# A change to a kernel

A Trainium2 kernel in raw Bass. Each change is traced through the code before it is run; then its result is given, and at the end why.

## The inputs

From the reference program:

~~~python
D_MODEL = 1024
BATCH = 1
SEQ = 512
DEPTH = 2
DEC_BATCH = 8
DEC_SEQ = 1
PAST_LEN = 256
PAGE_SIZE = 128
GROUP_W = D_MODEL // 4
HEAD_DIM = 64
N_HEADS_A = GROUP_W // HEAD_DIM
N_KV_HEADS = N_HEADS_A
N_IDX_HEADS = 8
IDX_DIM = 32
TOPK_MAX = 256
Q_BLOCK = 128
ROPE_THETA = 500000.0
B_W = GROUP_W
B_CONV = 3
C_W = GROUP_W
C_CONV = 31
D_HEAD_DIM = 64
D_HEADS = GROUP_W // D_HEAD_DIM
D_W = D_HEADS * D_HEAD_DIM
D_GROUPS = 2
D_STATE = 128
D_CONV = 4
D_XBC = D_W + 2 * D_GROUPS * D_STATE
SSD_CHUNK = 128
A_W = N_HEADS_A * HEAD_DIM
KV_W = N_KV_HEADS * HEAD_DIM
MIX_W = A_W + B_W + C_W + D_W
IN_SIZES = (A_W, KV_W, KV_W, N_IDX_HEADS * IDX_DIM, IDX_DIM, N_IDX_HEADS, B_W, B_W, B_W, 2 * C_W, D_W, D_XBC, D_HEADS)
IN_W = sum(IN_SIZES)
D_FF = -(-8 * D_MODEL // (3 * 256)) * 256
RMS_EPS = 1e-6
LN_EPS = 1e-5
kernel_name = 'hybrid_dsa_conv_ssd_decoder_step'
~~~

The reference program's inputs, by name, type and shape:

~~~text
x_prompt: float32 [1, 512, 1024]
x_sample: float32 [8, 1, 1024]
cache_k: float32 [2, 20, 128, 4, 64]
cache_v: float32 [2, 20, 128, 4, 64]
cache_kidx: float32 [2, 20, 128, 32]
page_table: int32 [8, 2]
state_bconv: float32 [2, 8, 2, 256]
state_cconv: float32 [2, 8, 30, 256]
state_dconv: float32 [2, 8, 3, 768]
state_ssm: float32 [2, 8, 4, 64, 128]
w_in: float32 [2, 1024, 3372]
w_out: float32 [2, 1024, 1024]
g_pre_mix: float32 [2, 1024]
g_post_mix: float32 [2, 1024]
g_pre_ffn: float32 [2, 1024]
g_post_ffn: float32 [2, 1024]
bconv_w: float32 [2, 3, 256]
cconv_w: float32 [2, 31, 256]
cconv_b: float32 [2, 256]
cln_g: float32 [2, 256]
cln_b: float32 [2, 256]
dconv_w: float32 [2, 4, 768]
dconv_b: float32 [2, 768]
dt_bias: float32 [2, 4]
a_log: float32 [2, 4]
d_skip: float32 [2, 4]
d_norm: float32 [2, 256]
ffn_gate: float32 [2, 1024, 2816]
ffn_up: float32 [2, 1024, 2816]
ffn_down: float32 [2, 2816, 1024]
~~~

## The kernel

This version passes the check below. Parts that the changes do not touch are left out, as marked.

~~~python
from contextlib import ExitStack
import numpy as np
import concourse.bass as bass
from concourse import mybir
F32 = mybir.dt.float32
F32R = mybir.dt.float32r
I32 = mybir.dt.int32
ALU = mybir.AluOpType
ACT = mybir.ActivationFunctionType
AX = mybir.AxisListType
P = 128
D_MODEL, SEQ, DEPTH, NS, PAST, PAGE = 1024, 512, 2, 8, 256, 128
HEADS, HD, IH, ID = 4, 64, 8, 32
TOPK_PROMPT, TOPK_SAMPLE = 128, 64
THETA = 500000.0
B_CONV, C_CONV, D_CONV = 3, 31, 4
D_FF = 2816
N_STATE = 128
W = 256
T = SEQ + NS
HALF = T // 2
KC = D_MODEL // P
FFC = D_FF // P
QT = SEQ // P
TOK_W = 4 * W + ID + IH
FEAT0 = TOK_W
DT0 = FEAT0 + 9 * W
RMS_EPS, LN_EPS = 1e-6, 1e-5
MASKED = -1e30
TAKEN = -3e38
SLOTS = 4
SLAB = KC * W
ROWS_A = [("g_pre_mix", 8), ("g_post_mix", 8), ("g_pre_ffn", 8), ("g_post_ffn", 8), ("bconv_w", 6),
          ("cconv_w", 62), ("cconv_b", 2), ("cln_g", 2), ("cln_b", 2), ("d_norm", 2)]
ROWS_B = [("dconv_w", 24), ("dconv_b", 6)]
AT = {}
# ... lines 37 to 40 left out
NA_ROWS, NB_ROWS = sum(n for _, n in ROWS_A), sum(n for _, n in ROWS_B)
CONST = {}
# ... lines 43 to 50 left out
N_CONST = _at
def shape_constants():
    c = np.zeros((P, N_CONST), np.float32)
    def put(name, v):
        a, n = CONST[name]
        c[:, a:a + n] = np.asarray(v, np.float32).reshape(P, n)
# ... lines 57 to 78 left out
def hybrid_decoder(nc, d, out):
# ... lines 80 to 83 left out
    def sb(name, shape, dt=F32):
        t = ctx.enter_context(nc.sbuf_tensor(name, shape, dt))
        address[name] = nc.sbuf_base - 4 * int(np.prod(shape[1:]))
        return t
    def over(name, under, at, shape, dt=F32R):
        return nc.alloc_sbuf_tensor_at(name, shape, dt, offset=address[under] + 4 * at)
    sems = []
    def sem(name):
        sems.append(ctx.enter_context(nc.semaphore(name)))
        return sems[-1]
    with ctx:
# ... lines 95 to 104 left out
        ya = sb("ya", [P, 2, T])
# ... lines 106 to 116 left out
        u_hi, u_lo = over("u_hi", "u", 0, [P, KC, T]), over("u_lo", "side", 0, [P, KC, T])
        hid_hi, hid_lo = over("hid_hi", "hid", 0, [P, FFC, T]), over("hid_lo", "arena", 0, [P, FFC, T])
        y_lo = [over(f"y_lo{k}", *(("hid", (12 + k) * T) if k < 6 else ("ya", (k - 6) * T)), [P, 1, T]) for k in range(KC)]
        m_lo = [over(f"m_lo{k}", *[("hid", (18 + k) * T), ("ya", (k - 4) * T), ("arena", 9888 + (k - 6) * T)][(k >= 4) + (k >= 6)],
                     [P, 1, T])[:, 0, :] for k in range(KC)]
        tw_hi = [over(f"tw_hi{i}", *at, [P, KC, W]) for i, at in enumerate((("ring", 2 * SLAB), ("hid", 2 * SLAB)))]
        tw_lo = [over(f"tw_lo{i}", *at, [P, KC, W]) for i, at in enumerate((("ring", 3 * SLAB), ("hid", 3 * SLAB)))]
        w_hi = [over(f"w_hi{i}", "ring", (4 + 2 * i) * KC * P, [P, KC, P]) for i in range(2)]
        w_lo = [over(f"w_lo{i}", "ring", (5 + 2 * i) * KC * P, [P, KC, P]) for i in range(2)]
        PS = ctx.enter_context(nc.psum_tensor("PS", [P, 8, 512], F32))
        def view(t, at, *dims):
            n = int(np.prod(dims))
            v = t[:, at:at + n]
            names = "abcd"[:len(dims)]
            if len(dims) == 1:
                return v
            return v.rearrange(f"p ({' '.join(names)}) -> p {' '.join(names)}",
                               **{k: m for k, m in zip(names[:-1], dims[:-1])})
        def const(name):
            a, n = CONST[name]
            return cst[:, a:a + n]
        def pcol(name, i):
            return par[:, 0, AT[name] + i:AT[name] + i + 1]
        ident, ones = const("ident"), const("ones")
        feat = view(hid, 0, 18, T)
        BX, GB, GC, GA, GG, ZG, XBC = 0, 2, 4, 6, 8, 10, 12
# ... lines 143 to 145 left out
        raw = [view(ring[:, i // 2, :], (i % 2) * KC * P, KC, P) for i in range(4)]
# ... lines 147 to 165 left out
        m_scaled = view(arena, 3744, KC, T)
        hid_gate, hid_f = ya, view(side, KC * T, 2, T)
        ffn_squares = view(side, 0, KC, T)
        OUT_PAIR = [0, 2, 3, 1]
# ... lines 170 to 206 left out
        def pair(i):
            return PS[:, 2 * i:2 * i + 2, 0:HALF]
        def bank(i):
            return PS[:, i, :]
        def halves(ap):
            return ap.rearrange("p (h n) -> p h n", h=2)
        def row(t, l):
            return t[bass.ds(l, 1)]
# ... lines 215 to 267 left out
            def _(act):
                for k in range(KC):
                    act.wait_ge(x_copied, k + 2)
                    act.activation(x_squares[:, k, :], x[:, k, :], ACT.Square).then_inc(x_squared, 1)
            @block.vector
            def _(dve):
                dve.wait_ge(x8_turned, 1)
                dve.tensor_copy(x[:, :, SEQ:T], view(PS[:, 7, :], 0, KC, NS)).then_inc(x_copied, 1)
                for c in range(KC):
                    dve.wait_ge(x_turned, c + 1)
                    dve.tensor_copy(x[:, c, 0:SEQ], bank(c)).then_inc(x_copied, 1)
                for l in range(DEPTH):
                    dve.wait_ge(params_turned, l + 1)
                    dve.tensor_copy(all_par[:, l, :], bank(2 + l)[:, 0:NA_ROWS + NB_ROWS]).then_inc(x_copied, 1)
                dve.wait_ge(x_copied, KC + 1 + DEPTH)
# ... lines 283 to 285 left out
        N_KV, N_STATES, N_TAILS, N_SSM = 6, 3, 6, 2
# ... lines 287 to 293 left out
        m_scaled_ready, m_hi_ready, m_lo_ready = sem("m_scaled_ready"), sem("m_hi_ready"), sem("m_lo_ready")
# ... lines 295 to 317 left out
        glu_act, gate_in, tails_turned, tails_ready = (sem("glu_act"), sem("gate_in"), sem("tails_turned"),
                                                       sem("tails_ready"))
        ssm_done = sem("ssm_done")
        cln_pe, cln_act, cln_dve = sem("cln_pe"), sem("cln_act"), sem("cln_dve")
        dn_pe, dn_act, dn_dve = sem("dn_pe"), sem("dn_act"), sem("dn_dve")
        b_done = sem("b_done")
        out_summed, out_ready = sem("out_summed"), sem("out_ready")
        raw_in = [sem(f"raw_in{i}") for i in range(4)]
        part_hi, part_lo = sem("part_hi"), sem("part_lo")
        u_scaled, u_hi_ready, u_lo_ready = sem("u_scaled"), sem("u_hi_ready"), sem("u_lo_ready")
        gate_summed, up_summed, gate_ready = sem("gate_summed"), sem("up_summed"), sem("gate_ready")
        hidden_made, hidden_hi, hidden_lo = sem("hidden_made"), sem("hidden_hi"), sem("hidden_lo")
        y_hi_ready, y_lo_ready = sem("y_hi_ready"), sem("y_lo_ready")
        down_part, down_ready = sem("down_part"), sem("down_ready")
        last_layer_sem = len(sems)
        FEAT_SLABS = [6, 7, 8, 4, 3, 5, 2, 0, 1]
        N_TOK = 5
        GU0 = KC
        DN0 = GU0 + 2 * FFC
        DOWN_PARTS = [(0, 6), (6, 6), (12, 5), (17, 5)]
        feat_tiles = []
        for s in FEAT_SLABS:
            for c in range(2):
                feat_tiles.append((s, c))
        FEAT_AT = {sc: i for i, sc in enumerate(feat_tiles)}
        def feat_count(*chunks):
            return 1 + max(FEAT_AT[(c // 2, c % 2)] for c in chunks)
        CONV_C_EARLY = 5
        STEPS = [(blk, h) for blk in range(QT) for h in range(HEADS)]
        IDX = [(blk, h) for blk in range(1, QT) for h in range(IH)]
        with nc.Fori(0, DEPTH) as layer:
            with nc.Block() as block:
                @block.sync
                def _(sp):
                    l = layer
                    def slab(n, w):
                        if n >= 2:
                            sp.wait_ge(slab_lo, n - 1)
                        sp.dma_start(slab_raw[n % 2][:, :, 0:w], cols("w_in", n * W, w)).then_inc(slab_in[n % 2], 16)
                    def cols(name, a, w):
                        return row(d[name], l).rearrange("o (k p) n -> p (o k) n", p=P)[:, :, a:a + w]
# ... lines 359 to 383 left out
                    for f, (s, c) in enumerate(feat_tiles):
                        if f < 4:
                            sp.wait_ge(slab_lo, 4 + f // 2)
                        else:
                            sp.wait_ge(tile_lo, f - 3)
                        sp.dma_start(raw[(f + 2) % 4], cols("w_in", FEAT0 + s * W + c * P, P)).then_inc(tile_in[(f + 2) % 4], 16)
                    for j in range(KC):
                        if j < 4:
                            sp.wait_ge(tile_lo, len(feat_tiles) - 3 + j)
                        else:
                            sp.wait_ge(part_lo, j - 3)
                        sp.dma_start(raw[j % 4], cols("w_out", j * P, P)).then_inc(raw_in[j % 4], 16)
                    def gate_up(j, col):
                        src = row(d["ffn_up" if j % 2 else "ffn_gate"], l)\
                            .rearrange("o (k p) n -> p (o k) n", p=P)[:, :, bass.ds(col, P)]
                        sp.dma_start(raw[j], src).then_inc(raw_in[j], 16)
                    with sp.Fori(0, FFC // 2) as i:
                        for j in range(4):
                            sp.wait_ge(part_lo, i * 4 + (GU0 + j - 3))
                            gate_up(j, i * (2 * P) + (j // 2) * P)
                    def down(q, col):
                        k, n = DOWN_PARTS[q]
                        src = row(d["ffn_down"], l).rearrange("o (k p) n -> p (o k) n", p=P)[:, k:k + n, bass.ds(col, P)]
                        sp.dma_start(raw[q][:, 0:n, :], src).then_inc(raw_in[q], 16)
                    with sp.Fori(0, KC) as m:
                        for q in range(4):
                            sp.wait_ge(part_lo, m * 4 + (DN0 + q - 3))
                            down(q, m * P)
                @block.tensor
                def _(pe):
                    def sum_squares(to, ready, first):
                        for k in range(KC):
                            pe.wait_ge(ready, first + k + 1)
                            for h in range(2):
                                last = pe.matmul(to[:, h, :], ones, squares[:, k, h * HALF:(h + 1) * HALF],
                                                 start=(k == 0), stop=(k == KC - 1))
                        last.then_inc(sums_ready, 1)
                    def sum_added(to, squares, n, ready, value):
                        for k, (s, v) in ((0, (added, n)), (KC - 1, (ready, value))):
                            pe.wait_ge(s, v)
                            for h in range(2):
                                last = pe.matmul(to[:, h, :], ones, squares[:, k, h * HALF:(h + 1) * HALF],
                                                 start=(k == 0), stop=(k > 0))
                        last.then_inc(sums_ready, 1)
                    chunks = lambda t, n=KC: [t[:, k, :] for k in range(n)]
                    def split_product(to, part, a_hi, a_lo, ks, first, last, base=0):
                        whi, wlo = w_hi[part % 2], w_lo[part % 2]
                        for k in ks:
                            begin, end = first and k == ks[0], last and k == ks[-1]
                            for w, a in ((whi, a_hi), (whi, a_lo), (wlo, a_hi)):
                                for h in range(2):
                                    ins = pe.matmul(to[:, h, :], w[:, k - base, :], a[k][:, h * HALF:(h + 1) * HALF],
                                                    start=(begin and w is whi and a is a_hi), stop=(end and w is wlo))
                        return ins
                    g = 0
                    for s in range(N_TOK):
# ... lines 440 to 460 left out
                        for t in range(QT + 1):
# ... lines 462 to 465 left out
                            for k in range(KC):
                                if s == 0 and t == 0:
                                    pe.wait_ge(m_lo_ready, k + 1)
                                u_k, lo_k = u_hi[:, k, t * P:t * P + m], m_lo[k][:, t * P:t * P + m]
                                pe.matmul(to, u_k, hi[:, k, :], start=(k == 0), stop=False)
# ... lines 471 to 486 left out
                    def feature_tile():
                        i = feat_i[0]
                        if i >= 2:
                            pe.wait_ge(feat_ready, i - 1)
                        pe.wait_ge(tile_lo, i + 1)
                        last = split_product(pair(i % 2), i, chunks(u_hi), m_lo, range(KC), True, True)
                        last.then_inc(feat_summed, 1)
                        feat_i[0] += 1
                    def spread(b):
                        if b >= 2:
                            pe.wait_ge(rows_used, b - 1)
                        pick = ident[0:NS, b:b + 1].broadcast_to([NS, P])
                        pe.matmul(bank(4 + 2 * (b % 2))[:, 0:W], pick, tok8[:, 0:W], start=True, stop=True)
                        pe.matmul(bank(5 + 2 * (b % 2))[:, 0:TOK_W - 3 * W], pick, tok8[:, 3 * W:TOK_W],
                                  start=True, stop=True).then_inc(rows_spread, 1)
# ... lines 502 to 664 left out
                    for q in range(4):
                        last = pe.transpose(bank(4)[0:NS, q * P:(q + 1) * P], dc[:, 2 + q, SEQ:T], ident)
                    last.then_inc(decd_pe, 1)
                    pe.wait_ge(decd_dve, 1)
                    for b in range(NS):
                        if b >= 2:
                            pe.wait_ge(decd_dve, b)
                        pe.matmul(bank(4 + b % 2), ident[0:NS, b:b + 1].broadcast_to([NS, P]), bc_rows,
                                  start=True, stop=True).then_inc(decd_pe, 1)
                    y_lows = [t[:, 0, :] for t in y_lo]
                    pe.wait_ge(cln_act, 3)
                    pe.wait_ge(decd_dve, NS + 1)
                    pe.wait_ge(y_lo_ready, 4)
                    pe.wait_ge(part_lo, 1)
                    split_product(pair(OUT_PAIR[0]), 0, chunks(u_hi), y_lows, range(4), True, False)
                    pe.wait_ge(dn_act, 2)
                    for c in range(2):
                        for h in range(2):
                            last = pe.matmul(pair(1)[:, h, :], ones, temp[:, 2 + c, h * HALF:(h + 1) * HALF],
                                             start=(c == 0), stop=(c == 1))
                    last.then_inc(dn_pe, 1)
                    pe.wait_ge(y_lo_ready, 6)
                    split_product(pair(OUT_PAIR[0]), 0, chunks(u_hi), y_lows, range(4, 6), False, False)
                    pe.wait_ge(part_lo, 2)
                    split_product(pair(OUT_PAIR[1]), 1, chunks(u_hi), y_lows, range(6), True, False)
                    pe.wait_ge(y_lo_ready, KC)
                    for m in range(2):
                        split_product(pair(OUT_PAIR[m]), m, chunks(u_hi), y_lows, range(6, KC), False, True)\
                            .then_inc(out_summed, 1)
                    pe.wait_ge(dn_act, 3)
                    for m in range(2, KC):
                        if m >= 4:
                            pe.wait_ge(out_ready, 2 * (m - 3))
                        pe.wait_ge(part_lo, m + 1)
                        split_product(pair(OUT_PAIR[m % 4]), m, chunks(u_hi), y_lows, range(KC), True, True)\
                            .then_inc(out_summed, 1)
                    pe.wait_ge(out_ready, 2 * 5)
                    sum_added(pair(0), squares, KC - 2, out_ready, 2 * KC)
# ... lines 703 to 706 left out
                    def hidden_product(i, c, q, summed):
                        pe.wait_ge(part_lo, i * 4 + (GU0 + 2 * c + q + 1))
                        split_product(pair(2 * c + q), q, chunks(u_hi), chunks(u_lo), range(KC), True, True).then_inc(summed, 1)
                    pe.wait_ge(part_lo, GU0 + 1)
                    for k in range(KC):
                        pe.wait_ge(u_lo_ready, k + 1)
                        last = split_product(pair(0), 0, chunks(u_hi), chunks(u_lo), [k], k == 0, k == KC - 1)
                    last.then_inc(gate_summed, 1)
                    hidden_product(0, 0, 1, up_summed)
# ... lines 716 to 722 left out
                    with pe.Fori(0, KC // 2) as i:
                        for c in range(2):
                            pe.wait_ge(down_ready, i * 4 + (2 * c + 2))
                            for q, (k, n) in enumerate(DOWN_PARTS):
                                pe.wait_ge(part_lo, i * 8 + (DN0 + 4 * c + q + 1))
                                split_product(pair(c), q, chunks(hid_hi, FFC), chunks(hid_lo, FFC), range(k, k + n), q == 0, q == 3, k)\
                                    .then_inc(down_part, 1)
# ... lines 730 to 732 left out
                def _(act):
                    def root_of(n, sums, scale, eps):
                        if n:
                            act.wait_ge(sums_ready, n)
                        act.activation(halves(root[:, :]), sums, ACT.Sqrt, bias=const("eps")[:, eps:eps + 1], scale=scale)\
                           .then_inc(root_ready, 1)
                    def slab_upper(s):
                        w = W if s < 4 else ID + IH + HEADS
                        act.wait_ge(slab_in[s % 2], 16 * (s // 2 + 1))
                        if s == 4:
                            act.wait_ge(dt_w_in, 16)
                        if s >= 2:
                            act.wait_ge(tok_summed, (QT + 1) * (s - 1))
                        act.copy(tw_hi[s % 2][:, :, 0:w], slab_raw[s % 2][:, :, 0:w]).then_inc(slab_hi, 1)
                    slab_upper(0)
                    root_of(0, pair(0), 1.0 / D_MODEL, 0)
                    for k in range(KC):
                        act.wait_ge(m_scaled_ready, k + 1)
                        act.copy(u_hi[:, k, :], m_scaled[:, k, :]).then_inc(m_hi_ready, 1)
                    slab_upper(1)
                    g = 0
                    act.wait_ge(dt_dve, 1)
                    for s in range(N_TOK):
                        w = W if s < 4 else ID + IH
                        for t in range(QT + 1):
                            act.wait_ge(tok_summed, g + 1)
                            if t < QT:
                                to = (tok_q, tok_k, tok_v, tok_qi, kiw)[s][:, t, :]
                            else:
                                to = tok8[:, s * W:s * W + w]
# ... lines 763 to 767 left out
                        if s + 2 < N_TOK:
                            slab_upper(s + 2)
                    def tile_upper(f):
                        act.wait_ge(tile_in[(f + 2) % 4], 16 * ((f + 2) // 4 + (f % 4 < 2)))
                        act.wait_ge(*((tok_summed, g) if f < 2 else (feat_summed, f - 1)))
                        act.copy(w_hi[f % 2][:, :, :], raw[(f + 2) % 4]).then_inc(tile_hi, 1)
                    tile_upper(0)
                    tile_upper(1)
# ... lines 776 to 779 left out
                    def feature_out(upto):
                        while feat_i[0] < upto:
                            i = feat_i[0]
                            s, c = feat_tiles[i]
                            if i + 2 < len(feat_tiles):
                                tile_upper(i + 2)
                            act.wait_ge(feat_summed, i + 1)
                            func = {GG // 2: ACT.Sigmoid, ZG // 2: ACT.Silu}.get(s, ACT.Copy)
                            act.activation(halves(feat[:, 2 * s + c, :]), pair(i % 2), func).then_inc(feat_ready, 1)
                            feat_i[0] += 1
# ... lines 790 to 819 left out
                    def upper(part, free, value, turn, n=KC):
                        act.wait_ge(raw_in[part % 4], turn)
                        act.wait_ge(free, value)
                        act.copy(w_hi[part % 2][:, 0:n, :], raw[part % 4][:, 0:n, :]).then_inc(part_hi, 1)
                    for n in range(2):
                        upper(n, feat_summed, len(feat_tiles), 16)
                    def y_upper(k, source):
                        act.copy(u_hi[:, k:k + 2, :], source).then_inc(y_hi_ready, 1)
                    for j in range(len(STEPS) + 1):
                        if j < len(STEPS):
# ... lines 830 to 857 left out
                    for h in range(HEADS):
                        act.wait_ge(segments, h + 1)
                        act.activation(decay[:, QT * h:QT * (h + 1), :], decay[:, QT * h:QT * (h + 1), :], ACT.Exp)\
                           .then_inc(ssd_act, 1)
                    act.copy(ya[:, :, SEQ:T], ya8[:, :, :]).then_inc(dec_out, 1)
                    act.wait_ge(dec_out, 5)
                    act.wait_ge(mixed_out, QT)
# ... lines 865 to 898 left out
                    for k in range(KC):
                        act.wait_ge(u_scaled, k + 1)
                        act.copy(u_hi[:, k, :], scaled[:, k, :]).then_inc(u_hi_ready, 1)
                    act.wait_ge(stored, layer * (16 * N_SSM) + 16 * N_SSM)
                    def hidden_tile(i, c, next_n):
                        for q, summed in ((0, gate_summed), (1, up_summed)):
                            part = GU0 + 2 * c + q + 2
                            upper(part, summed, i * 2 + (c + 1), i * 16 + 16 * (part // 4 + 1), next_n)
                            if q == 0:
                                act.activation(halves(hid_gate[:, c, :]), pair(2 * c), ACT.Silu).then_inc(gate_ready, 1)
                        act.wait_ge(hidden_made, i * 2 + (c + 1))
                        act.copy(hid_hi[:, bass.ds(i * 2 + c, 1), :], hid_f[:, c:c + 1, :]).then_inc(hidden_hi, 1)
# ... lines 911 to 916 left out
                    def down_tile(i, c, parts):
                        for q in parts:
                            part = DN0 + 4 * c + q + 2
                            upper(part, down_part, i * 8 + (4 * c + q + 1), i * 32 + 16 * (part // 4 + 1),
                                  DOWN_PARTS[part % 4][1])
                        act.wait_ge(down_part, i * 8 + (4 * c + 4))
                        act.copy(u[:, bass.ds(i * 2 + c, 1), :].rearrange("p o (h n) -> p (o h) n", h=2), pair(c))\
                           .then_inc(down_ready, 1)
                        act.activation(ffn_squares[:, bass.ds(i * 2 + c, 1), :].rearrange("p o (h n) -> p (o h) n", h=2),
                                       pair(c), ACT.Square).then_inc(down_ready, 1)
# ... lines 927 to 936 left out
                def _(dve):
                    made = [0]
                    def step(ins):
                        ins.then_inc(vec, 1)
                        made[0] += 1
                    def settle():
                        dve.wait_ge(vec, made[0])
                    def normalise(n, gain, to, made_sem, hi_sem, lo_sem, lower):
                        dve.wait_ge(root_ready, n + 1)
                        step(dve.reciprocal(rstd[:, :], root[:, :]))
                        settle()
                        for k in range(KC + 1):
                            if k < KC:
                                dve.scalar_tensor_tensor(to[:, k, :], x[:, k, :], pcol(gain, k), rstd[:, :],
                                                         ALU.mult, ALU.mult).then_inc(made_sem, 1)
                            if k:
                                dve.wait_ge(hi_sem, k)
                                dve.tensor_tensor(lower[k - 1], to[:, k - 1, :], u_hi[:, k - 1, :].bitcast(F32),
                                                  ALU.subtract).then_inc(lo_sem, 1)
                    def slab_lower(s):
                        w = W if s < 4 else ID + IH + HEADS
                        dve.wait_ge(slab_hi, s + 1)
                        dve.tensor_tensor(tw_lo[s % 2][:, :, 0:w], slab_raw[s % 2][:, :, 0:w],
                                          tw_hi[s % 2][:, :, 0:w].bitcast(F32), ALU.subtract).then_inc(slab_lo, 1)
                    dve.tensor_copy(par[:, :, :], all_par[:, bass.ds(layer, 1), :]).then_inc(params_ready, 1)
                    dve.wait_ge(params_ready, 1)
                    dve.memset(dt_v[:, QT * HEADS:], 0.0).then_inc(dt_dve, 1)
                    slab_lower(0)
                    normalise(0, "g_pre_mix", m_scaled, m_scaled_ready, m_hi_ready, m_lo_ready, m_lo)
                    slab_lower(1)
                    def rope(v, heads, rot, tables, p, blocks):
                        half = rot // 2
                        n = blocks * heads
                        a = rope_a[0:p, 0:n * rot].rearrange("p (t h r) -> p t h r", h=heads, r=rot)
                        b = rope_b[0:p, 0:n * rot].rearrange("p (t h r) -> p t h r", h=heads, r=rot)
                        tabs = [const(x)[0:p].rearrange("p (t r) -> p t r", t=blocks).unsqueeze(2) for x in tables]
                        full, part = [p, blocks, heads, rot], [p, blocks, heads, half]
                        for t in range(blocks):
                            step(dve.tensor_tensor(a[:, t], v[:, t], tabs[0][:, t].broadcast_to([p, heads, rot]), ALU.mult))
                            step(dve.tensor_tensor(b[:, t, :, 0:half], v[:, t, :, half:rot],
                                                   tabs[1][:, t].broadcast_to([p, heads, half]), ALU.mult))
                            step(dve.tensor_tensor(b[:, t, :, half:rot], v[:, t, :, 0:half],
                                                   tabs[2][:, t].broadcast_to([p, heads, half]), ALU.mult))
                        settle()
                        for t in range(blocks):
                            last = dve.tensor_tensor(v[:, t], a[:, t], b[:, t], ALU.add)
                            if t < blocks - 1:
                                step(last)
                        return last
                    def take_states():
                        dve.wait_ge(states_turned, 1)
                        dve.tensor_copy(ctx_c[:, :, :, 0:C_CONV - 1].rearrange("p c b t -> p (c b) t"),
                                        view(PS[:, 0, :], 0, 2 * NS, C_CONV - 1)).then_inc(states_ready, 1)
                        dve.tensor_copy(ctx_b[:, :, :, 0:2].rearrange("p c b t -> p (c b) t"),
                                        view(PS[:, 1, :], 0, 2 * NS, 2)).then_inc(states_ready, 1)
                        dve.tensor_copy(ctx_d[:, :, :, 0:3].rearrange("p c b t -> p (c b) t"),
                                        view(PS[:, 1, :], 32, 6 * NS, 3)).then_inc(states_ready, 1)
                        dve.tensor_copy(head_all.rearrange("p q h -> p (q h)"), PS[:, 1, 256:256 + 2 * HEADS]).then_inc(states_ready, 1)
# ... lines 995 to 1022 left out
                    def per_head(t):
                        return t.rearrange("p (b h) -> p b h", h=HEADS)
# ... lines 1025 to 1124 left out
                    dve.tensor_copy(self_pt[0:NS, :], bank(7)[0:NS, 64:96]).then_inc(dec_dve, 1)
                    def conv(to, source, name, chunk, taps, bias, chunks):
                        w = lambda tap: pcol(name, tap * chunks + chunk)
                        if bias is None:
                            step(dve.tensor_scalar(to[:, 0:SEQ], source[:, 0:SEQ], w(taps - 1), None, ALU.mult))
                        else:
                            step(dve.tensor_scalar(to[:, 0:SEQ], source[:, 0:SEQ], w(taps - 1), bias, ALU.mult, ALU.add))
                        for back in range(1, taps):
                            settle()
                            step(dve.scalar_tensor_tensor(to[:, back:SEQ], source[:, 0:SEQ - back], w(taps - 1 - back),
                                                          to[:, back:SEQ], ALU.mult, ALU.add))
                    def conv8(to, window, name, taps, chunks, scratch, bias):
                        w = par[:, 0, AT[name]:AT[name] + taps * chunks].rearrange("p (t c) -> p c t", c=chunks)
                        pr = scratch[:, 0:chunks * NS * taps].rearrange("p (c b t) -> p c b t", b=NS, t=taps)
                        for c in range(chunks):
                            step(dve.tensor_tensor(pr[:, c], window[:, c], w[:, c].unsqueeze(1).broadcast_to([P, NS, taps]), ALU.mult))
                        settle()
                        for c in range(chunks):
                            step(dve.tensor_reduce(to[:, c, SEQ:T], pr[:, c], AX.X, ALU.add))
                        settle()
                        if bias is not None:
                            for c in range(chunks):
                                step(dve.tensor_scalar(to[:, c, SEQ:T], to[:, c, SEQ:T], pcol(bias, c), None, ALU.add))
                            settle()
# ... lines 1149 to 1171 left out
                    def gate_c():
                        dve.wait_ge(feat_ready, feat_count(GA, GA + 1, GG, GG + 1))
                        for c in range(2):
                            dve.tensor_tensor(feat[:, GA + c, :], feat[:, GA + c, :], feat[:, GG + c, :], ALU.mult).then_inc(gate_in, 1)
                        dve.wait_ge(gate_in, 2)
                        for c in range(2):
                            step(dve.tensor_copy(ctx_c[:, c, :, C_CONV - 1], feat[:, GA + c, SEQ:T]))
                        settle()
                        conv8(feat[:, GG:GG + 2, :], ctx_c, "cconv_w", C_CONV, 2, prod_i, "cconv_b")
                        dve.sem_inc(cln_dve, 1)
# ... lines 1182 to 1195 left out
                    settle()
                    dve.wait_ge(feat_ready, feat_count(GC, GC + 1, BX, BX + 1, GB, GB + 1))
                    for c in range(2):
                        dve.tensor_tensor(feat[:, GC + c, :], feat[:, GC + c, :], feat[:, BX + c, :], ALU.mult).then_inc(gate_in, 1)
                    dve.wait_ge(gate_in, 4)
                    for c in range(2):
# ... lines 1202 to 1204 left out
                    def conv_c_tap():
                        back = taps_left.pop(0)
                        w = pcol("cconv_w", 2 * (C_CONV - 1 - back))
                        acc = feat[:, GG, back:SEQ]
                        if back:
                            settle()
                            step(dve.scalar_tensor_tensor(acc, feat[:, GA, 0:SEQ - back], w, acc, ALU.mult, ALU.add))
                        else:
                            step(dve.tensor_scalar(acc, feat[:, GA, 0:SEQ], w, pcol("cconv_b", 0), ALU.mult, ALU.add))
# ... lines 1214 to 1232 left out
                            step(dve.reciprocal(rden[:, b2], denom[:, b2]))
                            settle()
                            dve.tensor_scalar(rect[:, i % 2, 0:keys], rect[:, i % 2, 0:keys], rden[:, b2], None, ALU.mult)\
                               .then_inc(prob_ready, 1)
                        for _ in range(min(2, len(taps_left))):
                            conv_c_tap()
                    settle()
                    dve.sem_inc(conv_c_done, 1)
                    def lower(part, count, n=KC):
                        dve.wait_ge(part_hi, count)
                        dve.tensor_tensor(w_lo[part % 2][:, 0:n, :], raw[part % 4][:, 0:n, :],
                                          w_hi[part % 2][:, 0:n, :].bitcast(F32), ALU.subtract).then_inc(part_lo, 1)
                    def y_lower(k, source):
                        dve.wait_ge(y_hi_ready, k // 2 + 1)
                        for c in range(2):
                            dve.tensor_tensor(y_lo[k + c][:, 0, :], source[:, c, :], u_hi[:, k + c, :].bitcast(F32), ALU.subtract)\
                               .then_inc(y_lo_ready, 1)
                    lower(0, 1)
                    lower(1, 2)
                    conv8(feat[:, BX:BX + 2, :], ctx_b, "bconv_w", B_CONV, 2, prod_i, None)
                    for c in range(2):
                        conv(feat[:, BX + c, :], feat[:, GC + c, :], "bconv_w", c, B_CONV, None, 2)
                    settle()
                    for c in range(2):
                        dve.tensor_tensor(feat[:, BX + c, :], feat[:, BX + c, :], feat[:, GB + c, :], ALU.mult).then_inc(b_done, 1)
                    dve.wait_ge(dt_pe, 1)
                    cs4, dt4, we4 = (t.rearrange("p (c h) -> p c h", h=HEADS) for t in (cst_tok, dt_tok, w_end))
                    step(dve.tensor_copy(cst_tok, bank(6)[:, 0:QT * HEADS]))
                    dve.wait_ge(dt_pe, 6)
                    step(dve.tensor_copy(edt.rearrange("p q c b -> p (q c b)"), bank(7)[:, 0:32]))
                    dve.tensor_copy(dsk, bank(7)[:, 32:34]).then_inc(dt_dve, 1)
# ... lines 1264 to 1266 left out
                    for h in range(HEADS):
                        ends = bank(h)[:, P - 1:SEQ:P]
                        step(dve.tensor_tensor(we4[:, :, h], ends, cs4[:, :, h], ALU.subtract))
                    settle()
                    dve.sem_inc(dt_dve, 1)
                    for h in range(HEADS):
                        for c in range(QT):
                            step(dve.scalar_tensor_tensor(decay[:, h * QT + c, :], bank(h)[:, c * P:(c + 1) * P],
                                                          cs4[:, c, h:h + 1], const("later"), ALU.subtract, ALU.add))
                        settle()
                        dve.sem_inc(segments, 1)
# ... lines 1278 to 1317 left out
                    for c in range(2):
                        step(dve.scalar_tensor_tensor(dc[:, c, 0:SEQ], dc[:, c, 0:SEQ], dsk[:, c:c + 1], bank(2 + c), ALU.mult, ALU.add))
                    dve.wait_ge(state_pe, 2 * QT + 1)
                    dve.tensor_copy(ssm_rows.rearrange("p c n -> p (c n)"), bank(6)[:, 0:W]).then_inc(state_dve, 1)
                    dve.wait_ge(decd_pe, 1)
                    dve.tensor_copy(bc_rows, bank(4)[0:NS, :]).then_inc(decd_dve, 1)
                    dve.wait_ge(cln_act, 3)
                    dve.reciprocal(rstd[:, :], root[:, :]).then_inc(cln_dve, 1)
                    dve.wait_ge(cln_dve, 3)
                    for c in range(2):
                        f = feat[:, GG + c, :]
                        dve.scalar_tensor_tensor(f, f, pcol("cln_g", c), rstd[:, :], ALU.mult, ALU.mult).then_inc(cln_dve, 1)
                    y_lower(0, ya)
                    y_lower(2, feat[:, BX:BX + 2, :])
                    step(dve.tensor_tensor(dtx, edt[:, 1], dc[:, 0:2, SEQ:T], ALU.mult))
                    settle()
                    dve.wait_ge(ssm_in, layer * 16 + 16)
                    for b in range(NS):
                        dve.wait_ge(decd_pe, b + 2)
                        bc = bank(4 + b % 2)
                        pr = (prod_n, prod_n2)
                        for c in range(2):
                            step(dve.tensor_scalar(pr[c], bc[:, c * P:(c + 1) * P], dtx[:, c, b:b + 1], None, ALU.mult))
                        settle()
                        for c in range(2):
                            hs = ssm[:, 2 * b + c, :]
# ... lines 1344 to 1348 left out
                            if c == 0:
                                step(last)
                        last.then_inc(decd_dve, 1)
                        dve.wait_ge(decd_dve, b + 2)
                    dve.sem_inc(ssm_done, 1)
                    for c in range(2):
                        step(dve.scalar_tensor_tensor(dc[:, c, SEQ:T], dc[:, c, SEQ:T], dsk[:, c:c + 1], y_dec[:, c, :], ALU.mult, ALU.add))
                    settle()
                    for c in range(2):
                        step(dve.tensor_tensor(feat[:, ZG + c, :], feat[:, ZG + c, :], dc[:, c, :], ALU.mult))
                    settle()
                    dve.sem_inc(dn_dve, 1)
                    y_lower(4, feat[:, GG:GG + 2, :])
                    dve.wait_ge(dn_act, 3)
                    dve.wait_ge(cln_dve, 5)
                    step(dve.reciprocal(rstd[:, :], root[:, :]))
                    settle()
                    for c in range(2):
                        f = feat[:, ZG + c, :]
                        dve.scalar_tensor_tensor(f, f, pcol("d_norm", c), rstd[:, :], ALU.mult, ALU.mult).then_inc(dn_dve, 1)
                    y_lower(6, feat[:, ZG:ZG + 2, :])
                    for m in range(KC):
                        lower(m + 2, m + 3)
                    def add_normed(n, u, gain):
                        dve.wait_ge(root_ready, n + 1)
                        step(dve.reciprocal(rstd[:, :], root[:, :]))
                        settle()
                        for k in range(KC):
                            step(dve.scalar_tensor_tensor(u[:, k, :], u[:, k, :], pcol(gain, k), rstd[:, :], ALU.mult, ALU.mult))
                            settle()
                            dve.tensor_tensor(x[:, k, :], x[:, k, :], u[:, k, :], ALU.add).then_inc(x_updated, 1)
                    add_normed(1, mix, "g_post_mix")
                    dve.wait_ge(stored, layer * (16 * N_SSM) + 16 * N_SSM)
                    normalise(2, "g_pre_ffn", scaled, u_scaled, u_hi_ready, u_lo_ready, [u_lo[:, k, :] for k in range(KC)])
                    dve.wait_ge(u_lo_ready, KC)
                    def hidden_tile(i, c, next_n):
                        lower(2 * c + 2, i * 4 + (GU0 + 2 * c + 3), next_n)
                        dve.wait_ge(gate_ready, i * 2 + (c + 1))
                        dve.wait_ge(up_summed, i * 2 + (c + 1))
                        dve.tensor_tensor(halves(hid_f[:, c, :]), halves(hid_gate[:, c, :]), pair(2 * c + 1), ALU.mult)\
                           .then_inc(hidden_made, 1)
                        lower(2 * c + 3, i * 4 + (GU0 + 2 * c + 4), next_n)
                        dve.wait_ge(hidden_hi, i * 2 + (c + 1))
                        dve.tensor_tensor(hid_lo[:, bass.ds(i * 2 + c, 1), :], hid_f[:, c:c + 1, :],
                                          hid_hi[:, bass.ds(i * 2 + c, 1), :].bitcast(F32), ALU.subtract).then_inc(hidden_lo, 1)
                    with dve.Fori(0, FFC // 2 - 1) as i:
                        for c in range(2):
# ... lines 1396 to 1406 left out
                def _(pool):
                    l = layer
                    def tokens(t):
                        return row(t, l)[0:1, 0].rearrange("o (t p) h c -> p (o t) (h c)", p=P) if t.ndim == 5 else \
                            row(t, l)[0:1, 0].rearrange("o (t p) c -> p (o t) c", p=P)
                    def tile_lower(f):
                        pool.wait_ge(tile_hi, f + 1)
                        pool.tensor_tensor(w_lo[f % 2][:, :, :], raw[(f + 2) % 4], w_hi[f % 2][:, :, :].bitcast(F32),
                                           ALU.subtract).then_inc(tile_lo, 1)
                    pool.wait_ge(rope_done, 2)
                    pool.dma_start(tokens(k_prompt), tok_k).then_inc(kv_stored, 16)
# ... lines 1418 to 1431 left out
                    def conv_c_tap(back):
                        w = pcol("cconv_w", 2 * (C_CONV - 1 - back) + 1)
                        acc = feat[:, GG + 1, back:SEQ]
                        if back == 0:
                            pool.tensor_scalar(acc, feat[:, GA + 1, 0:SEQ], w, pcol("cconv_b", 1), ALU.mult, ALU.add)\
                                .then_inc(pool_step, 1)
                            return
                        tap = pool_tmp[back % 2][:, back:SEQ]
                        pool.tensor_scalar(tap, feat[:, GA + 1, 0:SEQ - back], w, None, ALU.mult).then_inc(pool_step, 1)
                        pool.wait_ge(pool_step, 2 * back)
                        pool.tensor_tensor(acc, acc, tap, ALU.add).then_inc(pool_step, 1)
# ... lines 1443 to 1450 left out
                    pool.dma_start(ssm, row(d["state_ssm"], l).rearrange("o b (c h) p n -> (h p) (o b c) n", c=2))\
                        .then_inc(ssm_in, 16)
                    for back in range(CONV_C_EARLY, C_CONV):
                        conv_c_tap(back)
                    pool.wait_ge(pool_step, 2 * C_CONV - 1)
                    pool.sem_inc(conv_c_done, 1)
                    pool.wait_ge(tails_ready, 4)
                    for src, lo, t_p, t_s in ((tail_b, 2, bconv_prompt, bconv_sample), (tail_c, 30, cconv_prompt, cconv_sample),
                                              (tail_d, 3, dconv_prompt, dconv_sample)):
                        pool.dma_start(row(t_p, l).rearrange("o b t c -> (o b t) c"), src[0:lo, :]).then_inc(tails_stored, 16)
                        pool.dma_start(row(t_s, l)[:, :, lo - 1].rearrange("o b c -> (o b) c"), src[lo:lo + NS, :])\
                            .then_inc(tails_stored, 16)
                    pool.wait_ge(state_dve, QT + 1)
                    pool.dma_start(row(ssm_prompt, l)[0:1, 0].rearrange("o (c h) p n -> (h p) (o c) n", c=2), ssm_rows)\
                        .then_inc(stored, 16)
                    pool.wait_ge(ssm_done, 1)
                    pool.dma_start(row(ssm_sample, l).rearrange("o b (c h) p n -> (h p) (o b c) n", c=2), ssm).then_inc(stored, 16)
                    def add_squares(squares, n, ready, first):
                        for m in range(1, KC - 1):
                            pool.wait_ge(ready, first + 2 * (m + 1))
                            if n + m > 1:
                                pool.wait_ge(added, n + m - 1)
                            pool.tensor_tensor(squares[:, 0, :], squares[:, 0, :], squares[:, m, :], ALU.add).then_inc(added, 1)
                    add_squares(squares, 0, out_ready, 0)
                    add_squares(ffn_squares, KC - 2, down_ready, 4)
# ... lines 1476 to 1486 left out
            def _(pe):
                for t in range(QT + 1):
                    m = P if t < QT else NS
                    for q in range(2):
                        n = 2 * t + q
                        if n >= 8:
                            pe.wait_ge(y_copied, n - 7)
                        for c in range(4):
                            last = pe.transpose(bank(n % 8)[0:m, c * P:(c + 1) * P], x[:, 4 * q + c, t * P:t * P + m], ident)
                        last.then_inc(y_turned, 1)
            @block.vector
            def _(dve):
                for t in range(QT + 1):
                    m = P if t < QT else NS
                    for q in range(2):
                        dve.wait_ge(y_turned, 2 * t + q + 1)
                        dve.tensor_copy(y_rows[0:m, t, 512 * q:512 * (q + 1)], bank((2 * t + q) % 8)[0:m, :]).then_inc(y_copied, 1)
            @block.sync
            def _(sp):
                for t in range(QT + 1):
                    sp.wait_ge(y_copied, 2 * t + 2)
                    to = y_prompt[0, t * P:(t + 1) * P, :] if t < QT else y_sample.rearrange("b s f -> (b s) f")
                    sp.dma_start(to, y_rows[0:P if t < QT else NS, t, :]).then_inc(y_stored, 16)
                sp.wait_ge(y_stored, 16 * (QT + 1))
    return nc
_INS = ["x_prompt", "x_sample", "cache_k", "cache_v", "cache_kidx", "page_table", "state_bconv", "state_cconv",
# ... lines 1513 to 1515 left out
_XBC = W + 4 * N_STATE
_OUTS = [(1, SEQ, D_MODEL), (NS, 1, D_MODEL), (DEPTH, 1, SEQ, HEADS, HD), (DEPTH, 1, SEQ, HEADS, HD),
# ... lines 1518 to 1520 left out
def kernel(**inputs):
# ... lines 1522 to 1525 left out
    for name in _INS:
        a = np.ascontiguousarray(inputs[name])
        arrays[f"in_{name}"] = a
        dram[name] = nc.dram_tensor(f"in_{name}", a.shape, mybir.dt.from_np(a.dtype), kind="ExternalInput").ap()
    arrays["constants"] = shape_constants()
    dram["constants"] = nc.dram_tensor("constants", arrays["constants"].shape, F32, kind="ExternalInput").ap()
    outs = [nc.dram_tensor(f"out_{i}", shape, F32, kind="ExternalOutput").ap() for i, shape in enumerate(_OUTS)]
# ... lines 1533 to 1536 left out
~~~

## The check

Each version is built for the chip and then run in the instruction-level simulator with its race detector on. The run must end, and the outputs must be finite and agree with the reference within bounds. A version can fail by a data race, a semaphore race, a deadlock, NaN or inf, wrong values, a read of memory that it has not written, or a refusal by the build. The simulator fills memory that was never written with NaN and refuses most reads of bytes that still belong to an earlier tile.

## Change 1, to the kernel above

~~~diff
--- before.py
+++ after.py
@@ -327,6 +327,7 @@
         u_scaled, u_hi_ready, u_lo_ready = sem("u_scaled"), sem("u_hi_ready"), sem("u_lo_ready")
         gate_summed, up_summed, gate_ready = sem("gate_summed"), sem("up_summed"), sem("gate_ready")
         hidden_made, hidden_hi, hidden_lo = sem("hidden_made"), sem("hidden_hi"), sem("hidden_lo")
+        y_lo_early = sem("y_lo_early")
         y_hi_ready, y_lo_ready = sem("y_hi_ready"), sem("y_lo_ready")
         down_part, down_ready = sem("down_part"), sem("down_ready")
         last_layer_sem = len(sems)
@@ -674,7 +675,7 @@
                     y_lows = [t[:, 0, :] for t in y_lo]
                     pe.wait_ge(cln_act, 3)
                     pe.wait_ge(decd_dve, NS + 1)
-                    pe.wait_ge(y_lo_ready, 4)
+                    pe.wait_ge(y_lo_early, 4)
                     pe.wait_ge(part_lo, 1)
                     split_product(pair(OUT_PAIR[0]), 0, chunks(u_hi), y_lows, range(4), True, False)
                     pe.wait_ge(dn_act, 2)
@@ -683,11 +684,11 @@
                             last = pe.matmul(pair(1)[:, h, :], ones, temp[:, 2 + c, h * HALF:(h + 1) * HALF],
                                              start=(c == 0), stop=(c == 1))
                     last.then_inc(dn_pe, 1)
-                    pe.wait_ge(y_lo_ready, 6)
+                    pe.wait_ge(y_lo_ready, 2)
                     split_product(pair(OUT_PAIR[0]), 0, chunks(u_hi), y_lows, range(4, 6), False, False)
                     pe.wait_ge(part_lo, 2)
                     split_product(pair(OUT_PAIR[1]), 1, chunks(u_hi), y_lows, range(6), True, False)
-                    pe.wait_ge(y_lo_ready, KC)
+                    pe.wait_ge(y_lo_ready, 4)
                     for m in range(2):
                         split_product(pair(OUT_PAIR[m]), m, chunks(u_hi), y_lows, range(6, KC), False, True)\
                             .then_inc(out_summed, 1)
@@ -744,9 +745,10 @@
                         if s >= 2:
                             act.wait_ge(tok_summed, (QT + 1) * (s - 1))
                         act.copy(tw_hi[s % 2][:, :, 0:w], slab_raw[s % 2][:, :, 0:w]).then_inc(slab_hi, 1)
-                    slab_upper(0)
                     root_of(0, pair(0), 1.0 / D_MODEL, 0)
                     for k in range(KC):
+                        if k == 4:
+                            slab_upper(0)
                         act.wait_ge(m_scaled_ready, k + 1)
                         act.copy(u_hi[:, k, :], m_scaled[:, k, :]).then_inc(m_hi_ready, 1)
                     slab_upper(1)
@@ -961,8 +963,8 @@
                     dve.tensor_copy(par[:, :, :], all_par[:, bass.ds(layer, 1), :]).then_inc(params_ready, 1)
                     dve.wait_ge(params_ready, 1)
                     dve.memset(dt_v[:, QT * HEADS:], 0.0).then_inc(dt_dve, 1)
+                    normalise(0, "g_pre_mix", m_scaled, m_scaled_ready, m_hi_ready, m_lo_ready, m_lo)
                     slab_lower(0)
-                    normalise(0, "g_pre_mix", m_scaled, m_scaled_ready, m_hi_ready, m_lo_ready, m_lo)
                     slab_lower(1)
                     def rope(v, heads, rot, tables, p, blocks):
                         half = rot // 2
@@ -1242,13 +1244,6 @@
                         dve.wait_ge(part_hi, count)
                         dve.tensor_tensor(w_lo[part % 2][:, 0:n, :], raw[part % 4][:, 0:n, :],
                                           w_hi[part % 2][:, 0:n, :].bitcast(F32), ALU.subtract).then_inc(part_lo, 1)
-                    def y_lower(k, source):
-                        dve.wait_ge(y_hi_ready, k // 2 + 1)
-                        for c in range(2):
-                            dve.tensor_tensor(y_lo[k + c][:, 0, :], source[:, c, :], u_hi[:, k + c, :].bitcast(F32), ALU.subtract)\
-                               .then_inc(y_lo_ready, 1)
-                    lower(0, 1)
-                    lower(1, 2)
                     conv8(feat[:, BX:BX + 2, :], ctx_b, "bconv_w", B_CONV, 2, prod_i, None)
                     for c in range(2):
                         conv(feat[:, BX + c, :], feat[:, GC + c, :], "bconv_w", c, B_CONV, None, 2)
@@ -1327,8 +1322,6 @@
                     for c in range(2):
                         f = feat[:, GG + c, :]
                         dve.scalar_tensor_tensor(f, f, pcol("cln_g", c), rstd[:, :], ALU.mult, ALU.mult).then_inc(cln_dve, 1)
-                    y_lower(0, ya)
-                    y_lower(2, feat[:, BX:BX + 2, :])
                     step(dve.tensor_tensor(dtx, edt[:, 1], dc[:, 0:2, SEQ:T], ALU.mult))
                     settle()
                     dve.wait_ge(ssm_in, layer * 16 + 16)
@@ -1358,6 +1351,11 @@
                         step(dve.tensor_tensor(feat[:, ZG + c, :], feat[:, ZG + c, :], dc[:, c, :], ALU.mult))
                     settle()
                     dve.sem_inc(dn_dve, 1)
+                    def y_lower(k, source):
+                        dve.wait_ge(y_hi_ready, k // 2 + 1)
+                        for c in range(2):
+                            dve.tensor_tensor(y_lo[k + c][:, 0, :], source[:, c, :], u_hi[:, k + c, :].bitcast(F32), ALU.subtract)\
+                               .then_inc(y_lo_ready, 1)
                     y_lower(4, feat[:, GG:GG + 2, :])
                     dve.wait_ge(dn_act, 3)
                     dve.wait_ge(cln_dve, 5)
@@ -1460,6 +1458,15 @@
                         pool.dma_start(row(t_p, l).rearrange("o b t c -> (o b t) c"), src[0:lo, :]).then_inc(tails_stored, 16)
                         pool.dma_start(row(t_s, l)[:, :, lo - 1].rearrange("o b c -> (o b) c"), src[lo:lo + NS, :])\
                             .then_inc(tails_stored, 16)
+                    for n in range(2):
+                        pool.wait_ge(part_hi, n + 1)
+                        pool.tensor_tensor(w_lo[n][:, :, :], raw[n], w_hi[n][:, :, :].bitcast(F32), ALU.subtract)\
+                            .then_inc(part_lo, 1)
+                    for k, source in ((0, ya), (2, feat[:, BX:BX + 2, :])):
+                        pool.wait_ge(y_hi_ready, k // 2 + 1)
+                        for c in range(2):
+                            pool.tensor_tensor(y_lo[k + c][:, 0, :], source[:, c, :], u_hi[:, k + c, :].bitcast(F32),
+                                               ALU.subtract).then_inc(y_lo_early, 1)
                     pool.wait_ge(state_dve, QT + 1)
                     pool.dma_start(row(ssm_prompt, l)[0:1, 0].rearrange("o (c h) p n -> (h p) (o c) n", c=2), ssm_rows)\
                         .then_inc(stored, 16)
~~~

### Trace

1. The hunks in order.
 - New semaphore `y_lo_early`, created before `last_layer_sem = len(sems)`.
 - PE: the wait `y_lo_ready 4` becomes `y_lo_early 4`; the waits 6 and KC on `y_lo_ready` become 2 and 4.
 - ACT: `slab_upper(0)` moves from before `root_of` to inside the `m_scaled` loop at k == 4 (`tw_hi[0]`, `slab_hi`).
 - DVE: `normalise(0, ...)` now precedes `slab_lower(0)` (`tw_lo[0]`, `slab_lo`).
 - DVE: `lower(0, 1)`, `lower(1, 2)`, `y_lower(0, ya)` and `y_lower(2, ...)` go; the helper `y_lower` is defined later.
 - Pool: the same two weight residuals (`part_lo`) and four y residuals (`y_lo[0..3]`, `y_lo_early`), after the tail stores and before `state_dve`.

2. Semaphore lifetime. Is `y_lo_early` reset between layers? It lies before the `last_layer_sem` mark, beside `y_lo_ready`. The clearing code is left out, but it is bounded by that mark, so the new semaphore falls in the same range as its neighbours.

3. Start of a layer: can ACT and DVE wait on each other? DVE writes scaled chunk 0 (`m_scaled_ready` 1), then chunk 1, then waits `m_hi_ready` 1. ACT copies chunks 0 to 3 as `m_scaled_ready` reaches 1 to 4. At k = 4 ACT runs `slab_upper(0)`, which waits only `slab_in[0]` 16 because s < 2. DVE meanwhile stops at `m_hi_ready` 5 with `m_scaled_ready` 6 posted. When the load arrives, ACT copies chunk 4 and DVE goes on. The slab 0 load cannot depend on `m_scaled`: previously both ACT and DVE stood behind that load before normalising. At the last trip `m_hi_ready` 8 frees the last `m_lo`, and DVE reaches `slab_lower(0)` with `slab_hi` 1 posted. No cycle.

4. Do the two moved slab operations collide with the normalisation? `tw_hi0` is ring words 4096 to 6143 and `tw_lo0` 6144 to 8191. `m_lo` lies in hid from 18·520 = 9360, in ya, and in arena from 9888; `m_scaled` is arena 3744 to 7903. `tw_hi1` and `tw_lo1` are hid 4096 to 8191, below 9360. All are disjoint. `slab(2)` waits `slab_lo` 1 before reusing `slab_raw[0]`, still after both readers. `root_of(0)` waits on no sum with n = 0, and the displaced `slab_upper(0)` waited only on a DMA, so it supplied no ordering for the sums.

5. Could PE read `tw_hi[0]` or `tw_lo[0]` too early, now that `m_lo_ready` precedes `slab_lo`? The PE waits at lines 440 to 460 are left out. Slabs 1 to 4 have no `m_lo_ready` wait in the loop and need their own slab wait per s. Nothing printed shows PE relying on DVE's former order.

6. `part_lo` now has two incrementers. Can a wait be met by the wrong engine? Pool posts 1 and 2. DVE posts 3 in `lower(2, 3)` after `part_hi` 3. That ACT copy overwrites `w_hi[0]`, whose part-0 products end in `out_summed` 1, which PE posts only after `pe.wait_ge(part_lo, 2)`. The exact `upper` call for part 2 is left out, but such a free condition places DVE's 3 after Pool's 2. SP's waits for j = 4 and j = 5 are 1 and 2, met by Pool only, and j = 6 needs 3. Order holds on that chain.

7. Weight residual data. Pool reads `raw[n]` and `w_hi[n]` after `part_hi` n+1; ACT waited `raw_in[n]` 16 and `feat_summed` 18 before copying. So `raw[n]` has landed and PE has finished with `w_lo[n]` from the feature tiles. SP overwrites `raw[0]` only after `part_lo` 1. The operand forms match Pool's own `tile_lower`: SBUF inputs, a bitcast F32 half and an F32R result. No PSUM operand appears, which the Trainium skill's PSUM page forbids for GpSimd.

8. The y residual sources. For k = 0, Pool waits `y_hi_ready` 1. ACT waits `dec_out` 5 and `mixed_out` QT beforehand, so ya is complete. For k = 2 it waits 2; the BX product carries `b_done`, and ACT must have consumed it to copy the upper half. The counts are those the DVE helper used. `y_lo_early` reaches 4; DVE's chunks 4 to 7 give `y_lo_ready` 2 and then 4. Both new PE thresholds fit. An unseen wait on `y_lo_ready` above 4 would be fatal, but none is printed.

9. Does DVE's `y_lower(6)` overwrite ya while Pool still reads it? `y_lo6` and `y_lo7` are ya chunks 0 and 1, and DVE's own waits in between, such as the `settle()` after `dtx`, used to separate them. DVE now waits `dn_act` 3 first. PE passes `y_lo_early` 4, does its partial product, waits `dn_act` 2 and then posts `dn_pe`. The root taken from pair(1) yields `dn_act` 3. Pool's four results are therefore complete before DVE passes; the ACT wait itself is left out, but its root must read those sums.

10. What did `y_lo[0..3]` hold before? Words 12·520 to 16·520 of hid are feat chunks 12 to 15, the XBC input. Can Pool write them while they are read? `y_hi_ready` 1 follows ACT's `segments` 4 waits, hence DVE's attention and decay work. XBC slabs 6, 7 and 8 head `FEAT_SLABS`, and its convolution feeds `dc`; its lines are left out. The tail transposes reading XBC are covered by `tails_ready` 4. Any view that the left-out lines place on these words is unseen; the old DVE position additionally followed `state_pe` and `cln_act` 3. Of the printed views, `tw_lo1` (hid 6144 to 8191) and `hid_hi` also lie there, the first used before XBC is written and the second only in the FFN.

11. Waits removed from DVE. `part_hi` 1 and 2 preceded the B convolution. ACT issues those copies before its attention loop, whose results DVE already consumes, and the PSUM page states ScalarE's queue is strict FIFO. `y_hi_ready` 1 and 2 preceded `dtx`, which reads `edt` and `dc` and no y buffer. `y_lower(4)` still waits 3, and its definition now precedes both uses.

12. Can Pool's new waits block progress? Pool's `ssm` load is issued before them, so DVE's `ssm_in` wait does not hang on them. The convolution increments also precede them. ACT reaches `y_hi_ready` 2 through segments and attention, and no printed step of that chain waits for the later `stored` DMAs. In the printed lines those are awaited only before FFN normalisation and writes. No cycle is formed.

13. PSUM. PE still waits `cln_act` 3 and `decd_dve` 9 before banks 0 and 1, and banks 4 and 5 stay behind `decd_dve` 9. Removing DVE's `y_lower` loses no bank reader.

14. The riskiest new access is Pool's read of ya against DVE's `y_lower(6)`; `dve.wait_ge(dn_act, 3)` closes it through PE. Remaining doubt sits with the aliases and waits in left-out lines. The forecast is a pass.

Verdict before the run: it passes the check (chance of passing: 79 in 100).

### Result

The version passed the check.

## Why change 1 passed

A near version failed with a semaphore race:

~~~text
SemaphoreRace: DVE (I-5970) increments semaphore 219:y_lo_ready from 4 to 5 and is not ordered after PE (I-2984)'s wait for it >= 4, which can be met by Pool (I-6436) (incremented it to 1), Pool (I-6437) (incremented it to 2), Pool (I-6439) (incremented it to 3), Pool (I-6440) (incremented it to 4) and also by Pool (I-6436) (incremented it to 1), Pool (I-6437) (incremented it to 2), Pool (I-6439) (incremented it to 3) and this update: on hardware the wait may pass after either.
~~~

From that version to this one:

~~~diff
--- before.py
+++ after.py
@@ -328,4 +328,5 @@
         gate_summed, up_summed, gate_ready = sem("gate_summed"), sem("up_summed"), sem("gate_ready")
         hidden_made, hidden_hi, hidden_lo = sem("hidden_made"), sem("hidden_hi"), sem("hidden_lo")
+        y_lo_early = sem("y_lo_early")
         y_hi_ready, y_lo_ready = sem("y_hi_ready"), sem("y_lo_ready")
         down_part, down_ready = sem("down_part"), sem("down_ready")
@@ -675,5 +676,5 @@
                     pe.wait_ge(cln_act, 3)
                     pe.wait_ge(decd_dve, NS + 1)
-                    pe.wait_ge(y_lo_ready, 4)
+                    pe.wait_ge(y_lo_early, 4)
                     pe.wait_ge(part_lo, 1)
                     split_product(pair(OUT_PAIR[0]), 0, chunks(u_hi), y_lows, range(4), True, False)
@@ -684,9 +685,9 @@
                                              start=(c == 0), stop=(c == 1))
                     last.then_inc(dn_pe, 1)
-                    pe.wait_ge(y_lo_ready, 6)
+                    pe.wait_ge(y_lo_ready, 2)
                     split_product(pair(OUT_PAIR[0]), 0, chunks(u_hi), y_lows, range(4, 6), False, False)
                     pe.wait_ge(part_lo, 2)
                     split_product(pair(OUT_PAIR[1]), 1, chunks(u_hi), y_lows, range(6), True, False)
-                    pe.wait_ge(y_lo_ready, KC)
+                    pe.wait_ge(y_lo_ready, 4)
                     for m in range(2):
                         split_product(pair(OUT_PAIR[m]), m, chunks(u_hi), y_lows, range(6, KC), False, True)\
@@ -1466,5 +1467,5 @@
                         for c in range(2):
                             pool.tensor_tensor(y_lo[k + c][:, 0, :], source[:, c, :], u_hi[:, k + c, :].bitcast(F32),
-                                               ALU.subtract).then_inc(y_lo_ready, 1)
+                                               ALU.subtract).then_inc(y_lo_early, 1)
                     pool.wait_ge(state_dve, QT + 1)
                     pool.dma_start(row(ssm_prompt, l)[0:1, 0].rearrange("o (c h) p n -> (h p) (o c) n", c=2), ssm_rows)\
~~~

The riskiest point is who counts the y residuals. The change moves chunks 0 to 3 to Pool, while DVE keeps chunks 4 to 7. Before its first residual, DVE's `y_lower(4)` waits only for `y_hi_ready` 3, which comes from ACT. No printed line orders that residual after Pool's fourth one or after PE's first wait.

The near version counted both engines on `y_lo_ready`. Its message says PE's wait for 4 could be met by Pool's four increments, or by three of Pool's and DVE's. With the second set, PE could read `y_lo[3]` before Pool had written it. The deciding rule, from the message, is that a wait must not be satisfiable by alternative, unordered increments.

Here Pool's y residuals increment only `y_lo_early`, and `pe.wait_ge(y_lo_early, 4)` needs all four. `y_lo_ready` comes from DVE alone, with thresholds 2 and 4, one per pair of chunks. In the kernel before the change, a single incrementer, DVE, protected the shared count.

`part_lo` still has two incrementers. Pool posts 1 and 2, and PE waits for 2 before the products that post `out_summed`. DVE's third increment needs `part_hi` 3, behind an ACT overwrite of `w_hi[0]` that likely waits for those products; that call is left out. The run reported no race there.

The trace in hindsight. The forecast was right. Step 8 decided it, giving `y_lo_early` 4 Pool increments and `y_lo_ready` 4 DVE increments, matched to thresholds 4, 2 and 4. It did not say that sharing one count would race; step 6 asked that question only of `part_lo`. Steps 2, 5, 6, 8, 9, 10 and 11 leaned partly on left-out lines: the clearing code, PE's slab waits, the part-2 `upper` call, the `y_upper` calls, the ACT wait behind `dn_act` 3, other aliases and attention waits. The pass settles those doubts for the simulator; the chip was not run.

To carry over. When part of a producer loop moves to another engine, check whether both engines still increment one semaphore. With increments of one, if nothing orders the second engine's increment after the first engine's increments that the wait counts, or after the wait, an intermediate threshold alone no longer identifies which results are ready.
